# A change to a kernel

A Trainium2 kernel in raw Bass. Each change is traced through the code before it is run; then its result is given, and at the end why.

## The inputs

From the reference program:

~~~python
D_MODEL = 1024
BATCH = 1
SEQ = 1024
DEPTH = 1
DEC_BATCH = 1
DEC_SEQ = 256
PAST_LEN = 128
GRID_W = 64
N_HEADS_NA = 8
HEAD_DIM = 64
NA_WIDTH = N_HEADS_NA * HEAD_DIM
NA_KH = 8
NA_KW = 16
N_FOURIER_GROUPS = 4
FOURIER_GROUP_DIM = 128
FOURIER_WIDTH = N_FOURIER_GROUPS * FOURIER_GROUP_DIM
IN_WIDTH = 3 * NA_WIDTH + FOURIER_WIDTH + 2 * D_MODEL
SPLITS = (NA_WIDTH, 2 * NA_WIDTH, 3 * NA_WIDTH, 3 * NA_WIDTH + FOURIER_WIDTH,
          3 * NA_WIDTH + FOURIER_WIDTH + D_MODEL)
N_EXPERTS = 16
EXPERT_FF = 2048
EC_CAPACITY_FACTOR = 2
RMS_EPS = 1e-6
kernel_name = "hybrid_na_fnet_ec_encoder"
_drawn_inputs = setup_inputs
def setup_inputs(seed: int = 0) -> dict:
    key = jax.random.key(seed)
    ks = jax.random.split(key, 16)
    f32 = jnp.float32
    nrm = lambda k, shape, s: jax.random.normal(k, shape, f32) * s
    return {
        "x_prompt": nrm(ks[0], (BATCH, SEQ, D_MODEL), 1.0),
        "x_sample": nrm(ks[1], (DEC_BATCH, DEC_SEQ, D_MODEL), 1.0),
        "norm1_g": 1.0 + nrm(ks[2], (DEPTH, D_MODEL), 0.02),
        "w_in": nrm(ks[3], (DEPTH, D_MODEL, IN_WIDTH), D_MODEL ** -0.5),
        "q_norm_g": 1.0 + nrm(ks[4], (DEPTH, HEAD_DIM), 0.02),
        "k_norm_g": 1.0 + nrm(ks[5], (DEPTH, HEAD_DIM), 0.02),
        "rpb": nrm(ks[6], (DEPTH, N_HEADS_NA, 2 * NA_KH - 1, 2 * NA_KW - 1), 0.5),
        "w_na_out": nrm(ks[7], (DEPTH, NA_WIDTH, D_MODEL), NA_WIDTH ** -0.5),
        "w_fourier": nrm(ks[8], (DEPTH, FOURIER_WIDTH, D_MODEL), FOURIER_WIDTH ** -0.5),
        "w_out": nrm(ks[9], (DEPTH, D_MODEL, D_MODEL), D_MODEL ** -0.5),
        "norm2_g": 1.0 + nrm(ks[10], (DEPTH, D_MODEL), 0.02),
        "w_router": nrm(ks[11], (DEPTH, D_MODEL, N_EXPERTS), D_MODEL ** -0.5),
        "w_gate_e": nrm(ks[12], (DEPTH, N_EXPERTS, D_MODEL, EXPERT_FF), D_MODEL ** -0.5),
        "w_up_e": nrm(ks[13], (DEPTH, N_EXPERTS, D_MODEL, EXPERT_FF), D_MODEL ** -0.5),
        "w_down_e": nrm(ks[14], (DEPTH, N_EXPERTS, EXPERT_FF, D_MODEL), EXPERT_FF ** -0.5),
    }
def setup_inputs(seed=0):
    import zlib
    import numpy as np
    out = dict(_drawn_inputs(seed))
    spreads = {}
    factors = {'norm1_g': 4.265, 'q_norm_g': 7.334, 'k_norm_g': 8.0, 'norm2_g': 3.862}
    for name, (base, spread) in spreads.items():
        noise = np.random.default_rng([zlib.crc32(name.encode()), seed]).standard_normal(out[name].shape)
        drawn = base * np.exp(spread * noise) if base else spread * noise
        out[name] = __import__('jax').numpy.asarray(drawn.astype(out[name].dtype))
    for name, factor in factors.items():
        out[name] = (out[name] * factor).astype(out[name].dtype)
    return out
~~~

## The kernel

This version passes the check below. Parts that the changes do not touch are left out, as marked.

~~~python
from contextlib import ExitStack
import concourse.bass as bass
import concourse.mybir as mybir
import numpy as np
F32 = mybir.dt.float32
F32R = mybir.dt.float32r
BF16 = mybir.dt.bfloat16
U32 = mybir.dt.uint32
ALU = mybir.AluOpType
ACT = mybir.ActivationFunctionType
AX = mybir.AxisListType
P = 128
D = 1024
KT = D // P
S_PROMPT, S_SAMPLE = 1024, 256
TOK = S_PROMPT + S_SAMPLE
NT = TOK // P
PT_TILES = S_PROMPT // P
CHUNKS = [(0, 512), (512, 512), (1024, 256)]
BANK = 512
GRID = 64
HEADS, DH = 8, 64
NA = HEADS * DH
KH, KW = 8, 16
FG, FD = 4, 128
F_COL = 3 * NA
GA_COL = F_COL + FG * FD
GF_COL = GA_COL + D
IN_W = GF_COL + D
EXPERTS, FF = 16, 2048
FT = FF // P
CAP_P = 2 * S_PROMPT // EXPERTS
CAP_S = 2 * S_SAMPLE // EXPERTS
CAP = CAP_P + CAP_S
EPS = 1e-6
MASKED = -1e30
S_ROWS = S_SAMPLE // GRID
S_BIAS = 2 * S_ROWS - 2
RPB_H, RPB_W = 2 * KH - 1, 2 * KW - 1
ROWS = S_PROMPT // GRID
TILE_COLS = P // ROWS
NEAR = 3 * TILE_COLS
PAD_H = 2 * ROWS - 1
PAD = PAD_H * RPB_W
BIAS_LOADS = 2 * TILE_COLS + 4
BRANCH_BANKS = (6, 7, 0, 1, 2, 3)
AHEAD = 4
V_BANKS = (3, 0, 1)
LISTS, HALF = 3, S_PROMPT // 2
A_TILES = 5
A_SLOTS = 3
F0_BANKS = (6, 7, 2)
P_SLOTS = 6
SKEW = 2 * GRID - 1
# ... lines 55 to 60 stand in the diff
    return (2 * (v // 4) + v % 2, v // 2 % 2) if v < 16 else (8 + (v - 16) // 2, v % 2)
def ahead(step):
    return [2 * step + LEAD, 2 * step + LEAD + 1] if step < 8 else [step + 8 + LEAD]
def attention_tiles():
    tiles = []
    last = S_PROMPT // P - 1
    for i in range(S_PROMPT // P):
        lo, hi = max(i - 1, 0), min(i + 1, last)
        tiles.append((lo, hi - lo + 1, "all" if i == 0 else "edge" if i == last else "inner"))
    for r in range(0, S_SAMPLE // GRID, 2):
        tiles.append((PT_TILES, 2, r))
    return tiles
TILES = attention_tiles()
X_PARTS = ((6, 0, 3), (7, 3, 3), (6, 6, 2))
D_FIRST = FT - 4
X_STEPS = (6, 7)
Y_BANKS = ((0, 1), (6, 7))
GU_PAIRS = 3
DOWN_BANKS = (2, 3, 4, 5)
def turns_of(j):
    return range(j - 5, j - 4) if 5 <= j < 11 else range(2 * j - 16, 2 * j - 14) if j >= 11 else range(0)
def build(nc, x, g1, w_in, q_g, k_g, rpb, w_na, w_fo, w_out, g2, w_r, w_g, w_u, w_d,
          dft_c, pos_c, pos_s, spos_c, spos_s, col_mask, y):
    ctx = ExitStack()
    with ctx:
        def sem(name):
            return ctx.enter_context(nc.semaphore(name))
# ... lines 88 to 124 left out
        H0 = region(0)
        hx_lo = {2: put("hx_lo2", [P, KT, S_SAMPLE], F32R)}
        ofT_s_at = region(0)
        ofT_s = put("ofT_s", [P, FG, S_SAMPLE])
        onaT_s_at = region(0)
        onaT_s = put("onaT_s", [P, NA // P, S_SAMPLE])
        lo_at = [region(0)]
        hx_lo[0] = put("hx_lo0", [P, KT, BANK], F32R)
        lo_at.append(region(0))
        hx_lo[1] = put("hx_lo1", [P, KT, BANK], F32R)
        ofT_at = region(0)
        ofT_p = put("ofT_p", [P, FG, S_PROMPT])
        onaT_at = region(0)
        onaT_p = put("onaT_p", [P, NA // P, S_PROMPT])
        Z0 = cursor[0]
        Z = [Z0]
        def z(name, shape, dt=F32):
            t = at(name, shape, Z[0], dt)
            Z[0] += -(-(2 if dt == BF16 else 4) * int(np.prod(shape[1:])) // 32) * 32
            return t
        x_in = [z(f"x_in{u}", [P, D]) for u in range(A_TILES)]
        xn_a = [z(f"xn_a{u}", [P, D]) for u in range(3)]
        junk_a = z("junk_a", [P, D])
        a_end = Z[0]
        Z[0] = Z0
        fT = [z(f"fT{u}", [P, TOK]) for u in range(2)]
        f_sum = z("f_sum", [P, 2, 4, P])
# ... lines 152 to 158 stand in the diff
        dft_sb = z("dft_sb", [P, 2 * FD])
        dft_i = z("dft_i", [P, 2, 2 * FD])
        parts_at = Z[0]
        f_w = [z(f"f_w{u}", [P, KT, FD]) for u in range(2)]
        f_hi = [z(f"f_hi{u}", [P, KT, FD], F32R) for u in range(2)]
        f_lo = [z(f"f_lo{u}", [P, KT, FD], F32R) for u in range(2)]
        f_end = Z[0]
        Z[0] = onaT_at
        raw_c = z("raw_c", [P, S_PROMPT])
        raw_s = z("raw_s", [P, S_PROMPT])
        pos_t = z("pos_t", [P, 2, RADIX, P])
        assert Z[0] <= Z0
        g_row = at("g_row", [P, D], onaT_s_at)
        clear_at = Z[0] = Z0 + F_END
        raw_near = z("raw_near", [P, 2, ROWS, NEAR])
        raw_sample = z("raw_sample", [P, 2, S_BIAS, GRID])
        rpb_wide = at("rpb_wide", [HEADS, PAD], clear_at)
        row_mask_1 = z("row_mask_1", [ROWS, ROWS])
        Z[0] = clear_at + 7 * 1024
        h_raw = z("h_raw", [P, KT, P])
        free_at = Z[0]
        hx_hi = {c: z(f"hx_hi{c}", [P, KT, CHUNKS[c][1]], F32R) for c in (0, 2)}
        tail_at = Z[0]
        o_rows = [z(f"o_rows{u}", [P, P]) for u in range(2)]
        assert Z[0] <= nc.sbuf_usable_end
        Z[0] = Z0
        qkvT = z("qkvT", [P, 3, TOK])
# ... lines 186 to 189 left out
        p_at = Z[0]
# ... lines 191 to 196 left out
        assert Z[0] <= parts_at
        Z[0] = parts_at
        w_high = [z(f"w_high{n}", [P, KT, P], F32R) for n in range(3)]
        w_low = [z(f"w_low{n}", [P, KT, P], F32R) for n in range(3)]
        assert Z[0] == f_end
        hi1_at = Z[0]
        hx_hi[1] = z("hx_hi1", [P, KT, CHUNKS[1][1]], F32R)
        assert Z[0] <= clear_at
        m_raw = [at(f"m_raw{u}", [P, KT, P], parts_at + 4 * KT * P * (2 + 3 * u)) for u in range(2)]
        Z[0] = clear_at
# ... lines 207 to 210 left out
        assert Z[0] <= free_at
        Z[0] = Z0
        mT = [z(f"mT{c}", [P, KT, BANK]) for c in range(2)]
        mT.append(at("mT2", [P, KT, S_SAMPLE], Z[0] - 4 * KT * S_SAMPLE))
        route_at = Z[0]
        Z[0] += 4 * KT * S_SAMPLE
        sig = [[z(f"sig{u}{n}", [P, BANK]) for n in range(2)] for u in range(2)]
        assert Z[0] <= parts_at
        branch_in = [[t[:, :, CHUNKS[c][0]:CHUNKS[c][0] + BANK] for t in (onaT_p, ofT_p)] for c in range(2)]
        branch_in.append([onaT_s[:, :, :], ofT_s[:, :, :]])
        lo_p = [at("onaT_lo_p", [P, 4, S_PROMPT], onaT_at, F32R), at("ofT_lo_p", [P, 4, S_PROMPT], ofT_at, F32R)]
        lo_s = [at("onaT_lo_s", [P, 4, S_SAMPLE], onaT_s_at, F32R), at("ofT_lo_s", [P, 4, S_SAMPLE], ofT_s_at, F32R)]
# ... lines 223 to 225 left out
        for c, start in enumerate((Z0 + 4 * KT * BANK, lo_at[0], Z0)):
# ... lines 227 to 229 left out
        w_out_sb = [at(f"w_out_sb{h}", [P, 4, D], a) for h, a in enumerate((lo_at[1], ofT_at))]
        w_out_lo = [at(f"w_out_lo{h}", [P, 4, D], a, F32R) for h, a in enumerate((lo_at[1], ofT_at))]
        w_out_hi = [at(f"w_out_hi{h}", [P, 4, D], a, F32R) for h, a in enumerate((hi1_at, onaT_at))]
# ... lines 233 to 239 left out
        Z[0] = route_at
        exp_tok = z("exp_tok", [P, NT, EXPERTS])
        aff_tok = z("aff_tok", [P, PT_TILES, EXPERTS])
        aff_tok_s = z("aff_tok_s", [P, NT - PT_TILES, EXPERTS])
# ... lines 244 to 246 left out
        aff_s = z("aff_s", [EXPERTS, S_SAMPLE])
# ... lines 248 to 256 left out
        assert Z[0] <= route_at + 4 * KT * S_SAMPLE
        Z[0] = H0
        raw = [at(f"raw{s}", [P, KT * 512], H0 + 4 * KT * 512 * place) for s, place in enumerate((0, 2, 3, 1))]
        Z[0] += RAW_SLOTS * 4 * KT * 512
# ... lines 261 to 264 left out
        assert Z[0] <= Z0
        w_hi = [z(f"w_hi{s}", [P, KT * 256], F32R) for s in range(UNIT_SLOTS)]
        w_lo = [z(f"w_lo{s}", [P, KT * 256], BF16) for s in range(UNIT_SLOTS)]
        assert Z[0] <= Z0 + 4 * (KT * TOK + KT * D)
# ... lines 269 to 276 left out
        lows_at = Z[0]
# ... lines 278 to 281 left out
        assert Z[0] <= nc.sbuf_usable_end
        ps = ctx.enter_context(nc.psum_tensor("ps", [P, 8 * BANK], F32))
        def bank(b, n=BANK, parts=slice(0, P), first=0):
            return ps[parts, b * BANK + first:b * BANK + first + n]
# ... lines 286 to 288 left out
        def hx_hi_tile(t):
            c = t // 4
            first = P * t - CHUNKS[c][0]
            return hx_hi[c][:, :, first:first + P]
        def hx_lo_tile(t):
            c = t // 4
            first = P * t - CHUNKS[c][0]
            return hx_lo[c][:, :, first:first + P]
# ... lines 297 to 300 left out
        def m_tile(t, k0, kn):
            c = t // 4
            first = P * t - CHUNKS[c][0]
            return mT[c][:, k0:k0 + kn, first:first + P]
        def proj_bank(j, cn):
            return bank(5 + j if j < 3 else 2 + j if j < 6 else j - 6, cn)
        def by_columns(n, c):
            if c == 2:
                return qkvT[:, n, S_PROMPT:TOK]
            half = ROWS // 2
            return qkvT[:, n, 0:S_PROMPT].rearrange("p (c r) -> p r c", r=ROWS)[:, half * c:half * c + half, :]
# ... lines 312 to 318 left out
        eps_ready = sem("eps_ready")
        g1_loaded = sem("g1_loaded")
        g_tr = sem("g_tr")
        g_ready = sem("g_ready")
        const_ready = sem("const_ready")
        small_loaded = sem("small_loaded")
        pad_ready = sem("pad_ready")
        pad_loaded = sem("pad_loaded")
        skew_stored = sem("skew_stored")
        mask_loaded = sem("mask_loaded")
        a_loaded = [sem(f"a_loaded{u}") for u in range(A_TILES)]
        a_stat = sem("a_stat")
        a_norm = sem("a_norm")
        a_tr = sem("a_tr")
        a_high = sem("a_high")
        a_out = sem("a_out")
        f_high = sem("f_high")
        f_wsplit = sem("f_wsplit")
        dft_loaded = sem("dft_loaded")
        f_tables = sem("f_tables")
        f_signed = sem("f_signed")
        f_turned = sem("f_turned")
        f_loaded = [sem(f"f_loaded{u}") for u in range(2)]
        f_first = sem("f_first")
        f_split = sem("f_split")
        f_proj = sem("f_proj")
        f_copied = sem("f_copied")
        f_chan = sem("f_chan")
        f_mixed = sem("f_mixed")
        f_pos = sem("f_pos")
        f_out = sem("f_out")
        h_loaded = sem("h_loaded")
        b_loaded = sem("b_loaded")
        b_step = sem("b_step")
        h_proj = sem("h_proj")
        h_sq = sem("h_sq")
        h_sqh = sem("h_sqh")
        h_sql = sem("h_sql")
        h_ss = sem("h_ss")
        h_ln = sem("h_ln")
        h_rinv = sem("h_rinv")
        h_qk = sem("h_qk")
        h_vT = sem("h_vT")
        h_vtr = sem("h_vtr")
        h_v = sem("h_v")
        s_ready = sem("s_ready")
        s_added = sem("s_added")
        p_exp = sem("p_exp")
        p_rec = sem("p_rec")
        o_scaled = sem("o_scaled")
        o_turned = sem("o_turned")
        p_tr = sem("p_tr")
        p_copied = sem("p_copied")
        pv_done = sem("pv_done")
        o_out = sem("o_out")
        m_raw_loaded = [sem(f"m_raw_loaded{u}") for u in range(2)]
        m_w_loaded = [sem(f"m_w_loaded{u}") for u in range(2)]
        h_high = sem("h_high")
# ... lines 377 to 450 left out
        def raw_half(v):
            c, half = place_of(v)
            n = 256 if v < 16 else 128
            return raw[c % RAW_SLOTS][:, :].rearrange("p (k n) -> p k n", n=2 * n)[:, :, n * half:n * half + n]
# ... lines 455 to 463 left out
        def _(sp):
            ts = bass.ts
            def f_load(g):
                sp.dma_start(f_w[g % 2][:, :, :], w_in[:, F_COL + g * FD:F_COL + (g + 1) * FD]
# ... lines 468 to 479 left out
            sp.dma_start(raw_c[:, :], pos_c[0:P, :]).then_inc(f_tables, 16)
            sp.dma_start(raw_s[:, :], pos_s[0:P, :]).then_inc(f_tables, 16)
            sp.dma_start(spos_c_sb[:, :, :], spos_c.rearrange("(k p) n -> p k n", p=P)).then_inc(f_tables, 16)
            sp.dma_start(spos_s_sb[:, :, :], spos_s.rearrange("(k p) n -> p k n", p=P)).then_inc(f_tables, 16)
            sp.dma_start(g2_sb[:, :], g2).then_inc(small_loaded, 16)
            for n, g in enumerate((q_g, k_g)):
                for half in range(2):
                    sp.dma_start(qk_g[DH * half:DH * half + DH, n:n + 1], g.rearrange("(p o) -> p o", o=1))\
                      .then_inc(small_loaded, 16)
            sp.dma_start(wr_sb[:, :, :], w_r.rearrange("(k p) e -> p k e", p=P)).then_inc(small_loaded, 16)
            for g in range(2, FG):
# ... lines 491 to 495 left out
            def bias_loads(hp):
# ... lines 497 to 502 left out
                for hh in range(2):
                    for ri in range(2):
                        rows = skew[bass.ds((hp * 2 + hh) * RPB_H + (KH - S_ROWS + 1 - ri), S_BIAS), :, :]
                        src = bass.AP(rows.tensor, rows.offset + (GRID - 1),
                                      [[SKEW - 1, GRID], [GRID * SKEW, S_BIAS], [1, GRID]])
                        sp.dma_start(raw_sample[GRID * ri:GRID * ri + GRID, hh, :, :], src).then_inc(b_loaded, 16)
# ... lines 509 to 573 left out
            for t in range(PT_TILES):
# ... lines 575 to 578 left out
            load_residual(PT_TILES + 1)
# ... lines 580 to 585 left out
            for t in range(PT_TILES, NT):
# ... lines 587 to 617 left out
        def _(pool):
# ... lines 619 to 649 left out
            pool.wait_ge(f_proj, 3 * FG)
# ... lines 651 to 683 left out
            pool.wait_ge(f_out, 3 * FG)
# ... lines 685 to 765 left out
                pool.indirect_dma_start(y, bass.IndirectOffsetOnAxis(idx_scatter[0:CAP_S, 1:2], 0),
                                        ye_s[:, :], None, compute_op=ALU.add).then_inc(scattered, 16)
            pool.wait_ge(scattered, 32 * EXPERTS)
        @block.scalar
        def _(act):
            act.preload_act_table_set("natural_log_exp_and_others")
            act.wait_ge(eps_ready, 1)
            def inv_rms(step, n, src, u, length):
                act.wait_ge(step, n + 1)
                act.activation(lnv[:, u:u + 1], src, ACT.Ln, bias=eps[:, 0:1], scale=1.0 / length)\
                   .then_inc(step, 1)
                act.wait_ge(step, n + 2)
                act.activation(rstd[:, u:u + 1], lnv[:, u:u + 1], ACT.Exp, scale=-0.5).then_inc(step, 1)
            def statistics(t):
                u = t % A_TILES
                act.wait_ge(a_loaded[u], t // A_TILES * 16 + 16)
                act.activation(junk_a[:, :], x_in[u][:, :], ACT.Square, accum_out=ss[:, u:u + 1]).then_inc(a_stat, 1)
                inv_rms(a_stat, t * 3, ss[:, u:u + 1], u, D)
            def tokens_high(t):
                act.wait_ge(a_tr, t + 1)
                act.activation(hx_hi_tile(t), a_slot(t), ACT.Copy).then_inc(a_high, 1)
            def f_weight_high(g):
                act.wait_ge(f_loaded[g % 2], g // 2 * 16 + 16)
                if g >= 2:
                    act.wait_ge(f_proj, 3 * (g - 1))
                act.activation(f_hi[g % 2][:, :, :], f_w[g % 2][:, :, :], ACT.Copy).then_inc(f_high, 1)
            def f_copies(g):
# ... lines 793 to 799 stand in the diff
                statistics(t)
                if t >= 2:
                    tokens_high(t - 2)
                if t == 3:
                    f_weight_high(0)
            for t in (NT - 2, NT - 1):
                tokens_high(t)
            f_weight_high(1)
# ... lines 808 to 816 stand in the diff
                f_copies(g)
            with act.Fori(0, HEADS // 2) as hp:
                def rinv_of(j):
                    cn = CHUNKS[j % 3][1]
                    act.wait_ge(h_ss, hp * 6 + (j + 1))
                    if j >= 2:
                        act.wait_ge(h_qk, hp * 6 + (j - 1))
                    act.activation(rinv[j % 2][:, 0:cn], bank(3 + j % 2, cn), ACT.Ln, bias=eps[:, 0:1],
                                   scale=1.0 / DH).then_inc(h_ln, 1)
                    act.wait_ge(h_ln, hp * 6 + (j + 1))
                    act.activation(rinv[j % 2][:, 0:cn], rinv[j % 2][:, 0:cn], ACT.Exp, scale=-0.5)\
                       .then_inc(h_rinv, 1)
                def exponent(j):
                    nk = TILES[j // 2][1] * P
                    act.wait_ge(s_added, hp * 20 + (j + 1))
                    u = j % P_SLOTS
                    act.activation(p_sb[u][:, 0:nk], p_sb[u][:, 0:nk], ACT.Exp, scale=-1.0,
                                   bias=neg_max[:, u:u + 1], accum_out=row_sum[:, u:u + 1])\
                       .then_inc(p_exp, 1)
                for j in range(9):
                    c0, cn = CHUNKS[j % 3]
                    if j == 8:
                        for n in range(2):
                            exponent(n)
                    act.wait_ge(h_proj, hp * 9 + (j + 1))
                    if j < 6:
                        if j >= 2:
                            act.wait_ge(h_ss, hp * 6 + (j - 1))
                        act.activation(sq[j % 2][:, 0:cn], proj_bank(j, cn), ACT.Square).then_inc(h_sq, 1)
                        act.wait_ge(h_sq, hp * 6 + (j + 1))
                        act.activation(sq_hi[j % 2][:, 0:cn], sq[j % 2][:, 0:cn], ACT.Copy).then_inc(h_sqh, 1)
                    else:
                        act.activation(by_columns(2, j % 3), as_rows(proj_bank(j, cn), j % 3), ACT.Copy)\
# ... lines 850 to 854 left out
                def copied(j):
# ... lines 856 to 859 left out
                    act.activation(pT[j % 4][:, 0:blocks, :],
                                   bank(2 + j % 2, blocks * P).rearrange("p (k n) -> p k n", n=P),
                                   ACT.Copy).then_inc(p_copied, 1)
# ... lines 863 to 869 left out
            def split_high(c, u):
# ... lines 871 to 874 left out
                act.activation(branch_hi[c][u][:, :, :], branch_in[c][u], ACT.Copy).then_inc(part_high, 1)
# ... lines 876 to 881 left out
            def gate_high(q, u):
                act.wait_ge(m_raw_loaded[u], 16 * q + 16)
                act.wait_ge(m_gate, 2 * (q - 1) + u + 1)
                act.activation(w_high[u][:, :, :], m_raw[u][:, :, :], ACT.Copy).then_inc(m_high, 1)
            def branch_high(q, u):
                act.wait_ge(m_w_loaded[u], 16 * q + 16)
                act.activation(m_w_hi[u][:, :, :], m_w[u][:, :, :], ACT.Copy).then_inc(m_w_high, 1)
# ... lines 889 to 902 left out
            for n in range(KT):
                act.wait_ge(wout_loaded[n], 16)
                act.activation(w_out_hi[n // 4][:, n % 4, :], w_out_sb[n // 4][:, n % 4, :], ACT.Copy)\
# ... lines 906 to 913 left out
            for t in range(PT_TILES):
# ... lines 915 to 921 left out
            act.activation(exp_tok[:, 0:PT_TILES, :], log_tok[:, 0:PT_TILES, :], ACT.Exp).then_inc(r_exp, 1)
# ... lines 923 to 932 left out
            for t in range(PT_TILES, NT):
                token_norm(t)
            act.wait_ge(r_shifted, 2)
            act.activation(exp_tok[:, PT_TILES:NT, :], log_tok[:, PT_TILES:NT, :], ACT.Exp).then_inc(r_exp, 1)
            act.preload_act_table(ACT.Silu)
            def high_part(e, v, first=False):
# ... lines 939 to 941 left out
                if not first:
                    wait_consumed(act, e, v - UNIT_SLOTS)
                act.activation(unit(w_hi, w), raw_half(w), ACT.Copy).then_inc(hi_ready, 1)
            act.wait_ge(o_mm, NT)
            for v in range(LEAD):
                high_part(0, v, first=True)
            def token_high(n):
                act.wait_ge(x_out, 3 * n + 3)
                act.activation(x_hl[:, :, 0, :], x_f[:, :, :], ACT.Copy).then_inc(x_hi_ready, 1)
                act.activation(x_b[:, :, :], x_f[:, :, :], ACT.Copy).then_inc(x_b_ready, 1)
            token_high(0)
            for e in range(EXPERTS):
                def low_sums(j):
# ... lines 955 to 958 left out
                    act.activation(lows[j % 2][:, :, :], gate_up(b)[:, :, CAP:2 * CAP], ACT.Copy)\
# ... lines 960 to 965 left out
                def act_high(pair):
                    act.wait_ge(act_f_ready, e * FT + (2 * pair + 2))
                    act.activation(act_b[:, 2 * pair:2 * pair + 2, :], act_f[pair % 2][:, :, :], ACT.Copy)
                    act.activation(act_hl[:, 2 * pair:2 * pair + 2, 0, :], act_f[pair % 2][:, :, :], ACT.Copy)\
                       .then_inc(act_hi_ready, 1)
                def y_lows(d):
# ... lines 972 to 974 left out
                    act.activation(y_low[d % 2][:, :], bank(DOWN_BANKS[d % 4], CAP, first=CAP), ACT.Copy)\
# ... lines 976 to 1000 left out
        def _(dve):
# ... lines 1002 to 1005 left out
            def times_gain(out, src, gain, inner):
                return dve.tensor_tensor(out, src, gain.rearrange("p (k o) -> p k o", o=1)
                                         .broadcast_to([P, gain.shape[1], inner]), ALU.mult)
            dve.memset(head_ones[:, :], 0.0).then_inc(ones_cleared, 1)
            for half in range(2):
                a = DH * half
# ... lines 1012 to 1020 left out
                dve.wait_ge(a_stat, t * 3 + 3)
                dve.scalar_tensor_tensor(xn_a[t % A_SLOTS][:, :], x_in[u][:, :], rstd[:, u:u + 1], g_row[:, :],
                                         ALU.mult, ALU.mult).then_inc(a_norm, 1)
            def tokens_low(t):
                dve.wait_ge(a_high, t + 1)
                dve.tensor_tensor(hx_lo_tile(t), a_slot(t), hx_hi_tile(t).bitcast(F32), ALU.subtract)\
                   .then_inc(a_out, 1)
            def f_weight_low(g):
                dve.wait_ge(f_high, g + 1)
                dve.tensor_tensor(f_lo[g % 2][:, :, :], f_w[g % 2][:, :, :], f_hi[g % 2][:, :, :].bitcast(F32),
                                  ALU.subtract).then_inc(f_wsplit, 1)
            for t in range(NT):
                norm(t)
                if t >= 2:
                    tokens_low(t - 2)
                if t == 3:
                    f_weight_low(0)
            for t in (NT - 2, NT - 1):
                tokens_low(t)
            f_weight_low(1)
            dve.wait_ge(dft_loaded, 16)
            c_part, s_part = dft_sb[:, 0:FD], dft_sb[:, FD:2 * FD]
            for n in range(2):
                sign = 1.0 - 2.0 * n
                dve.tensor_scalar(dft_i[:, n, 0:FD], s_part, sign, None, ALU.mult).then_inc(f_signed, 1)
                dve.tensor_scalar(dft_i[:, n, FD:2 * FD], c_part, -sign, None, ALU.mult).then_inc(f_signed, 1)
            def butterflies(g):
# ... lines 1048 to 1054 stand in the diff
                dve.wait_ge(f_first, g * 6 + 2)
                dve.tensor_tensor(f_pair[:, 0, :, :], f_sum[:, 0, 0:2, :], f_sum[:, 0, 2:4, :], ALU.add)\
                   .then_inc(f_first, 1)
                dve.tensor_tensor(f_pair[:, 1, :, :], f_sum[:, 0, 0:2, :], f_sum[:, 0, 2:4, :], ALU.subtract)\
                   .then_inc(f_first, 1)
                dve.tensor_tensor(f_odd[:, 0, :], f_sum[:, 1, 1, :], f_sum[:, 1, 3, :], ALU.subtract)\
                   .then_inc(f_first, 1)
                dve.tensor_tensor(f_odd[:, 1, :], f_sum[:, 1, 1, :], f_sum[:, 1, 3, :], ALU.add)\
                   .then_inc(f_first, 1)
                dve.wait_ge(f_first, g * 6 + 6)
                dve.tensor_tensor(f_part[:, 0, :], f_pair[:, 0, 0, :], f_pair[:, 0, 1, :], ALU.add).then_inc(f_split, 1)
                dve.tensor_tensor(f_part[:, 1, :], f_pair[:, 0, 0, :], f_pair[:, 0, 1, :], ALU.subtract)\
                   .then_inc(f_split, 1)
                dve.tensor_copy(f_part[:, 2:4, :], f_pair[:, 1, :, :]).then_inc(f_split, 1)
                for n, scale in enumerate((SQRT_HALF, -SQRT_HALF)):
                    dve.scalar_tensor_tensor(f_part[:, 4 + n, :], f_odd[:, 0, :], scale, f_sum[:, 1, 0, :],
                                             ALU.mult, ALU.add).then_inc(f_split, 1)
# ... lines 1072 to 1092 stand in the diff
                if g + 2 < FG:
                    f_weight_low(g + 2)
                if g + 1 < FG:
                    butterflies(g + 1)
                f_outs(g)
            dve.wait_ge(small_loaded, 16 * 6)
            dve.tensor_scalar(qk_g[:, 0:1], qk_g[:, 0:1], DH ** -0.5, None, ALU.mult).then_inc(const_ready, 1)
            dve.wait_ge(const_ready, CONSTS)
            with dve.Fori(0, HEADS // 2) as hp:
                def squares_low(j):
                    cn = CHUNKS[j % 3][1]
                    dve.wait_ge(h_sqh, hp * 6 + (j + 1))
                    if j >= 2:
                        dve.wait_ge(h_ss, hp * 6 + (j - 1))
                    dve.tensor_tensor(sq_lo[j % 2][:, 0:cn], sq[j % 2][:, 0:cn], sq_hi[j % 2][:, 0:cn].bitcast(F32),
                                      ALU.subtract).then_inc(h_sql, 1)
                squares_low(0)
                for j in range(6):
                    n = j // 3
                    c0, cn = CHUNKS[j % 3]
                    if j + 1 < 6:
                        squares_low(j + 1)
                    dve.wait_ge(h_rinv, hp * 6 + (j + 1))
                    dve.scalar_tensor_tensor(by_columns(n, j % 3), as_rows(proj_bank(j, cn), j % 3), qk_g[:, n:n + 1],
                                             as_rows(rinv[j % 2][:, 0:cn], j % 3), ALU.mult, ALU.mult)\
                       .then_inc(h_qk, 1)
                def value_rows(c):
# ... lines 1120 to 1123 left out
                def bias_of(j):
# ... lines 1125 to 1131 left out
                    first = S_ROWS - 2 - kind
                    return bias_sample[:, j % 2, first:first + S_ROWS, :]
                def add_bias(j):
# ... lines 1135 to 1141 left out
                    dve.tensor_tensor_reduce(
                        out=p_sb[u][:, 0:nk], in0=bank(4 + j % 4, nk),
                        in1=bias_of(j).rearrange("p r c -> p (r c)"), scale=-1.0, scalar=3.0e38,
# ... lines 1145 to 1160 left out
                def attended(t):
                    dve.wait_ge(o_turned, hp * NT + (t + 2))
                    if t < PT_TILES:
                        out = onaT_p[:, bass.ds(hp, 1), :].rearrange("p o (r c) -> p (o c) r", c=GRID)\
                            [:, TILE_COLS * t:TILE_COLS * t + TILE_COLS, :]
                        src = bank(t % 2, P, first=P).rearrange("p (c r) -> p c r", r=ROWS)
                    else:
                        out = onaT_s[:, bass.ds(hp, 1), P * t - S_PROMPT:P * t - S_PROMPT + P]
                        src = bank(t % 2, P, first=P).rearrange("p (o n) -> p o n", o=1)
                    dve.tensor_scalar(out, src, 1.0, None, ALU.mult).then_inc(o_out, 1)
# ... lines 1171 to 1247 left out
            count = [0]
            slices = [0]
            def step(instruction):
                count[0] += 1
                instruction.then_inc(r_dve, 1)
                dve.wait_ge(r_dve, count[0])
# ... lines 1254 to 1263 left out
            def rounds(aff, top, first, last, cap):
                for k in range(8 * first, 8 * last, 8):
# ... lines 1266 to 1269 left out
                if 8 * last == cap:
                    dve.wait_ge(r_dve, count[0])
# ... lines 1272 to 1286 left out
            for t in range(PT_TILES):
                if 2 <= t + 2 < PT_TILES:
# ... lines 1289 to 1298 left out
            logits(PT_TILES - 2)
            gained(PT_TILES - 1)
            logits(PT_TILES - 1)
            shifted_logits(0, PT_TILES, 1)
# ... lines 1303 to 1311 left out
            for n, more in enumerate((2, 3, 3, 3, 3, 2)):
# ... lines 1313 to 1316 left out
            columns = bank(6, 4 * EXPERTS).rearrange("p (a n) -> p a n", n=2 * EXPERTS)
            dve.tensor_copy(half_2[:, :, :], columns[:, :, EXPERTS:2 * EXPERTS]).then_inc(r_half, 1)
            step(dve.tensor_copy(sought[:, :, :], columns[:, :, 0:EXPERTS]))
            for t in range(PT_TILES, NT):
# ... lines 1321 to 1324 left out
            for t in range(PT_TILES, NT):
# ... lines 1326 to 1333 left out
            for t in range(PT_TILES, NT):
                residual(t)
                normed(t)
            for t in range(PT_TILES, NT):
                gained(t)
                logits(t)
            shifted_logits(PT_TILES, NT - PT_TILES, 2)
            dve.tensor_tensor(aff_tok_s[:, :, :], exp_tok[:, PT_TILES:NT, :], over_experts(r_sum[:, PT_TILES:NT]),
                              ALU.mult).then_inc(r_aff, 1)
            dve.wait_ge(r_tr, 4)
            step(dve.tensor_copy(aff_s[:, :], bank(0, S_SAMPLE, slice(0, EXPERTS))))
# ... lines 1345 to 1361 left out
            def gated_rows(e, half):
                p, q = Y_BANKS[half]
                cols = slice(BANK * half, BANK * half + BANK)
                dve.wait_ge(y_tr, e * KT + (4 * half + 4))
# ... lines 1366 to 1371 left out
            for e in range(EXPERTS):
# ... lines 1373 to 1384 left out
                def act_low(pair):
                    pairs = slice(2 * pair, 2 * pair + 2)
                    dve.wait_ge(act_hi_ready, e * 8 + (pair + 1))
                    dve.tensor_tensor(act_hl[:, pairs, 1, :], act_f[pair % 2][:, :, :],
# ... lines 1389 to 1431 left out
        def _(pe):
            def product(out, pairs):
                for n, (lhsT, rhs) in enumerate(pairs):
                    op = pe.matmul(out, lhsT, rhs, start=n == 0, stop=n == len(pairs) - 1)
                return op
# ... lines 1437 to 1454 left out
                tokens = hx_lo[c][:, :, :] if n == 2 else hx_hi[c][:, :, :]
                for k in range(KT):
                    op = pe.matmul(bank(c if g else F0_BANKS[c], cn), weights[:, k, :], tokens[:, k, :],
                                   start=n == 0 and k == 0, stop=n == 2 and k == KT - 1)
                return op
            def f_project(g):
                pe.wait_ge(f_wsplit, g + 1)
                for c in range(len(CHUNKS)):
                    pe.wait_ge(f_copied, g * 3 + (c - 2))
                    for n in range(3):
                        op = f_pass(g, c, n)
                    op.then_inc(f_proj, 1)
            for t in range(NT):
                turned_tokens(t)
                if t == 5:
                    pe.wait_ge(g_ready, 1)
                    pe.wait_ge(f_wsplit, 1)
                    pe.wait_ge(a_out, 4)
                if 5 <= t < 8:
                    op = f_pass(0, 0, t - 5)
                if t == 7:
                    op.then_inc(f_proj, 1)
            for c in (1, 2):
                pe.wait_ge(a_out, (0, 8, NT)[c])
                for n in range(3):
                    op = f_pass(0, c, n)
# ... lines 1481 to 1519 stand in the diff
                if g + 1 < FG:
# ... lines 1521 to 1527 stand in the diff
                return product(out, [(w_high[n][:, k, :], high[:, k, :]) for k in range(KT)]
                               + [(w_high[n][:, k, :], low[:, k, :]) for k in range(KT)]
                               + [(w_low[n][:, k, :], high[:, k, :]) for k in range(KT)])
            pe.wait_ge(const_ready, CONSTS)
            with pe.Fori(0, HEADS // 2) as hp:
                def sum_squares(j):
                    cn = CHUNKS[j % 3][1]
                    pe.wait_ge(h_sql, hp * 6 + (j + 1))
                    if j >= 2:
                        pe.wait_ge(h_ln, hp * 6 + (j - 1))
                    product(bank(3 + j % 2, cn), [(pair_ones[:, :], part[j % 2][:, 0:cn]) for part in (sq_hi, sq_lo)])\
                        .then_inc(h_ss, 1)
                def values(c):
                    c0, cn = CHUNKS[c]
                    pe.wait_ge(h_vT, hp * 3 + max(c + 1, 2))
                    for t in range(cn // P):
                        op = pe.transpose(bank(V_BANKS[c], P, first=P * t), qkvT[:, 2, c0 + P * t:c0 + P * t + P],
                                          ident[:, :])
                    op.then_inc(h_vtr, 1)
                for j in range(8):
                    c0, cn = CHUNKS[j % 3]
                    if 3 <= j < 6:
                        pe.wait_ge(h_qk, hp * 6 + (j - 2))
# ... lines 1551 to 1557 stand in the diff
                    if 1 <= j < 7:
                        sum_squares(j - 1)
                def scores(j):
                    t, hh = j // 2, j % 2
                    first, blocks, _ = TILES[t]
                    part = slice(DH * hh, DH * hh + DH)
                    if j >= 4:
                        pe.wait_ge(s_added, hp * 20 + (j - 3))
                    pe.matmul(bank(4 + j % 4, P * blocks), qkvT[part, 0, P * t:P * t + P],
                              qkvT[part, 1, P * first:P * (first + blocks)], start=True, stop=True).then_inc(s_ready, 1)
                def transposed(j):
                    pe.wait_ge(p_exp, hp * 20 + (j + 1))
                    if j >= 2:
                        pe.wait_ge(p_copied, hp * 20 + (j - 1))
                    if j == 1:
                        pe.wait_ge(h_v, hp * 3 + 1)
                    for k in range(TILES[j // 2][1]):
                        op = pe.transpose(bank(2 + j % 2, P, first=P * k), p_sb[j % P_SLOTS][:, P * k:P * k + P],
                                          ident[:, :])
                    op.then_inc(p_tr, 1)
                def attend(j):
                    t, hh = j // 2, j % 2
                    first, blocks, _ = TILES[t]
                    cols = slice(DH * hh, DH * hh + DH)
                    pe.wait_ge(p_copied, hp * 20 + (j + 1))
                    if j == 0:
                        pe.wait_ge(h_v, hp * 3 + 3)
                    if t >= 2:
                        pe.wait_ge(o_out, hp * NT + t)
                    product(bank(t % 2, DH, first=DH * hh),
                            [(pT[j % 4][:, k, :], v_tok[:, first + k, cols]) for k in range(blocks)])\
                        .then_inc(pv_done, 1)
                def turned(t):
                    pe.wait_ge(o_scaled, hp * NT + (t + 1))
                    pe.transpose(bank(t % 2, P, first=P), o_rows[t % 2][:, :], ident[:, :]).then_inc(o_turned, 1)
# ... lines 1593 to 1620 left out
            def branch_sums(q, u):
# ... lines 1622 to 1628 left out
                product(bank(branch_bank(q, u), CHUNKS[c][1]),
# ... lines 1630 to 1632 left out
            def project(t):
# ... lines 1634 to 1637 left out
                for k in range(KT):
# ... lines 1639 to 1641 left out
                    for n, (tokens, weights) in enumerate(passes):
                        for half in range(2):
                            op = pe.matmul(bank(2 * u + half), tokens[u][:, k, :],
                                           weights[k // 4][:, k % 4, BANK * half:BANK * half + BANK],
# ... lines 1646 to 1656 left out
            def route(t):
                u = t % 2
                pe.wait_ge(o_h2, t + 1)
                product(bank(4 + 2 * u, EXPERTS),
# ... lines 1661 to 1666 left out
            for t in range(PT_TILES):
# ... lines 1668 to 1673 left out
            pe.wait_ge(o_x1, PT_TILES)
            gate_sums(q, 0)
            route(PT_TILES - 2)
            turn(PT_TILES - 1)
            gate_sums(q, 1)
            route(PT_TILES - 1)
            pe.wait_ge(o_logc, PT_TILES)
            for u in range(2):
                branch_sums(q, u)
            for q in range(2 * KT + 1, 3 * KT):
# ... lines 1684 to 1690 left out
                if q == 3 * KT - 1:
                    pe.wait_ge(r_top, 1)
                    for n, src in enumerate((top_p[0], top_p[2])):
                        op = pe.transpose(bank(6, 2 * EXPERTS, first=2 * EXPERTS * n), src[:, :],
# ... lines 1695 to 1705 left out
            for t in range(PT_TILES, NT):
                project(t)
            for t in range(PT_TILES, NT):
# ... lines 1709 to 1711 left out
            for a in range(NT - PT_TILES):
# ... lines 1713 to 1715 left out
            for n, src in enumerate((top_s[0], top_s[2])):
                op = pe.transpose(bank(1, EXPERTS, slice(0, CAP_S), EXPERTS * n), src[:, :],
                                  ident[0:EXPERTS, 0:EXPERTS])
            op.then_inc(r_tr, 1)
            def expert_turn(n, i):
# ... lines 1721 to 1730 left out
                if sample:
                    pe.transpose(bank(b, P, first=col), xg_s[:, P * k:P * k + P], ident[:, :])
                else:
                    op = pe.transpose(bank(b, P, first=col + CAP_S), xg_p[:, P * k:P * k + P], ident[:, :])
# ... lines 1735 to 1762 left out
            def back(e, d):
# ... lines 1764 to 1767 left out
                pe.transpose(bank(p, P, first=col), yT[d % 2][:, CAP_S:CAP], ident[:, :])
# ... lines 1769 to 1832 left out
def dft_tables():
    def angles(n):
        return 2.0 * np.pi * (np.outer(np.arange(n), np.arange(n)) % n) / n
    a = angles(FD)
    tables = [np.concatenate([np.cos(a), np.sin(a)], 1)]
    for n in (S_PROMPT, S_SAMPLE):
        norm = 1.0 / np.sqrt(n * FD)
# ... lines 1840 to 1870 left out
~~~

## The check

Each version is built for the chip and then run in the instruction-level simulator with its race detector on. The run must end, and the outputs must be finite and agree with the reference within bounds. A version can fail by a data race, a semaphore race, a deadlock, NaN or inf, wrong values, a read of memory that it has not written, or a refusal by the build. The simulator fills memory that was never written with NaN and refuses most reads of bytes that still belong to an earlier tile.

## Change 1, to the kernel above

~~~diff
--- before.py
+++ after.py
@@ -55,6 +55,9 @@
 RADIX = PT_TILES
 SQRT_HALF = 0.5 ** 0.5
 F_END = 88 * 1024
+F_SLOTS = RADIX // 2 + 1
+F_PAIRS = ((F_SLOTS, F_SLOTS + 1), (0, 1), (2, 3), (4,))
+F_MIXED = (1, 3, 5, 6)
 CHUNKS_E, UNITS = 12, 24
 RAW_SLOTS, UNIT_SLOTS, LEAD = 4, 6, 4
 def place_of(v):
@@ -152,7 +155,9 @@
         f_pair = z("f_pair", [P, 2, 2, P])
         f_odd = z("f_odd", [P, 2, P])
         f_part = z("f_part", [P, RADIX, P])
-        f_mix = [z(f"f_mix{u}", [P, NT, 2 * FD]) for u in range(2)]
+        mix_end = Z[0] + 2 * 4 * NT * 2 * FD
+        f_mix = [z(f"f_mix{u}", [P, F_SLOTS + 2, 2, FD + 1]) for u in range(2)]
+        Z[0] = mix_end
         assert a_end <= Z[0]
         spos_c_sb = z("spos_c_sb", [P, NT - PT_TILES, S_SAMPLE])
         spos_s_sb = z("spos_s_sb", [P, NT - PT_TILES, S_SAMPLE])
@@ -793,7 +798,7 @@
                 for c, (c0, cn) in enumerate(CHUNKS):
                     act.wait_ge(f_proj, g * 3 + (c + 1))
                     if g >= 2:
-                        act.wait_ge(f_chan, g * 5 - 5)
+                        act.wait_ge(f_chan, len(F_PAIRS) * (g - 1))
                     act.activation(fT[g % 2][:, c0:c0 + cn], bank(c if g else F0_BANKS[c], cn), ACT.Copy)\
                        .then_inc(f_copied, 1)
             for t in range(NT):
@@ -808,9 +813,13 @@
             f_copies(0)
             f_weight_high(2)
             act.wait_ge(f_tables, 16 * 4)
-            for half, table in enumerate((raw_c, raw_s)):
-                act.activation(pos_t[:, half, :, :], table[:, :].rearrange("p (b a) -> p a b", a=RADIX), ACT.Copy)\
+            def turned_table(half, table, a0, a1, sign):
+                act.activation(pos_t[:, half, a0:a1, :],
+                               table[:, :].rearrange("p (b a) -> p a b", a=RADIX)[:, a0:a1, :], ACT.Copy, scale=sign)\
                    .then_inc(f_turned, 1)
+            turned_table(0, raw_c, 0, RADIX, 1.0)
+            turned_table(1, raw_s, 0, F_SLOTS, 1.0)
+            turned_table(1, raw_s, F_SLOTS, RADIX, -1.0)
             f_copies(1)
             f_weight_high(3)
             for g in range(2, FG):
@@ -1048,7 +1057,7 @@
                 parts = fT[g % 2][:, 0:S_PROMPT].rearrange("p (t n) -> p t n", n=P)
                 dve.wait_ge(f_copied, g * 3 + 2)
                 if g >= 1:
-                    dve.wait_ge(f_chan, g * 5)
+                    dve.wait_ge(f_chan, len(F_PAIRS) * g)
                 dve.tensor_tensor(f_sum[:, 0, :, :], parts[:, 0:4, :], parts[:, 4:8, :], ALU.add).then_inc(f_first, 1)
                 dve.tensor_tensor(f_sum[:, 1, :, :], parts[:, 0:4, :], parts[:, 4:8, :], ALU.subtract)\
                    .then_inc(f_first, 1)
@@ -1072,21 +1081,23 @@
                     dve.scalar_tensor_tensor(f_part[:, 6 + n, :], f_odd[:, 1, :], scale, f_sum[:, 1, 2, :],
                                              ALU.mult, ALU.add).then_inc(f_split, 1)
             def f_mixes(g):
-                for pair in range(NT // 2):
-                    dve.wait_ge(f_chan, g * 5 + (pair + 1))
+                for pair, slots in enumerate(F_PAIRS):
+                    src = bank(3 + pair % 2, 2 * FD * len(slots)).rearrange("p (t h n) -> p t h n", h=2, n=FD)
+                    dve.wait_ge(f_chan, g * len(F_PAIRS) + (pair + 1))
                     if g >= 2 and pair == 0:
                         dve.wait_ge(f_pos, g * 3 - 3)
-                    dve.tensor_copy(f_mix[g % 2][:, 2 * pair:2 * pair + 2, :],
-                                    bank(3 + pair % 2).rearrange("p (t n) -> p t n", n=2 * FD))\
-                       .then_inc(f_mixed, 1)
+                    dve.tensor_copy(f_mix[g % 2][:, slots[0]:slots[-1] + 1, :, 0:FD], src).then_inc(f_mixed, 1)
+                    if pair in (1, 2):
+                        dve.tensor_copy(f_mix[g % 2][:, slots[0]:slots[-1] + 1, :, FD:FD + 1], src[:, :, :, 0:1])\
+                           .then_inc(f_mixed, 1)
             def f_outs(g):
+                dve.wait_ge(f_pos, g * 3 + 1)
+                dve.tensor_copy(ofT_s[:, g, :], bank(7, S_SAMPLE)).then_inc(f_out, 1)
                 for half in range(2):
-                    dve.wait_ge(f_pos, g * 3 + (half + 1))
+                    dve.wait_ge(f_pos, g * 3 + (half + 2))
                     dve.tensor_copy(ofT_p[:, g, :].rearrange("p (b a) -> p a b", a=RADIX)
                                     [:, 4 * half:4 * half + 4, :],
                                     bank(5 + half).rearrange("p (a b) -> p a b", b=P)).then_inc(f_out, 1)
-                dve.wait_ge(f_pos, g * 3 + 3)
-                dve.tensor_copy(ofT_s[:, g, :], bank(7, S_SAMPLE)).then_inc(f_out, 1)
             butterflies(0)
             for g in range(FG):
                 f_mixes(g)
@@ -1481,39 +1492,48 @@
                 op.then_inc(f_proj, 1)
             def f_channels(g):
                 straight, plus, minus = dft_sb[:, :], dft_i[:, 0, :], dft_i[:, 1, :]
-                real = [(f_part[:, 0, :],), (f_part[:, 4, :], f_part[:, 6, :], minus),
-                        (f_part[:, 2, :], f_part[:, 3, :], minus), (f_part[:, 5, :], f_part[:, 7, :], plus),
-                        (f_part[:, 1, :],), (f_part[:, 5, :], f_part[:, 7, :], minus),
-                        (f_part[:, 2, :], f_part[:, 3, :], plus), (f_part[:, 4, :], f_part[:, 6, :], plus)]
-                samples = [(fT[g % 2][:, P * t:P * t + P],) for t in range(PT_TILES, NT)]
-                for pair in range(NT // 2):
+                sources = [(f_part[:, 0, :],), (f_part[:, 4, :], f_part[:, 6, :], minus),
+                           (f_part[:, 2, :], f_part[:, 3, :], minus), (f_part[:, 5, :], f_part[:, 7, :], plus),
+                           (f_part[:, 1, :],)]
+                sources += [(fT[g % 2][:, P * t:P * t + P],) for t in range(PT_TILES, NT)]
+                for pair, slots in enumerate(F_PAIRS):
                     if pair == 0:
+                        pe.wait_ge(f_copied, g * 3 + 3)
+                        if g:
+                            pe.wait_ge(f_mixed, F_MIXED[3] * (g - 1) + F_MIXED[2])
+                    if pair == 1:
                         pe.wait_ge(f_split, g * 7 + 7)
-                        pe.wait_ge(f_copied, g * 3 + 3)
-                    if g or pair >= 2:
-                        pe.wait_ge(f_mixed, g * 5 + (pair - 1))
-                    for slot in (2 * pair, 2 * pair + 1):
-                        src = (real + samples)[slot]
+                        if g:
+                            pe.wait_ge(f_mixed, F_MIXED[3] * g)
+                    if pair >= 2:
+                        pe.wait_ge(f_mixed, F_MIXED[3] * g + F_MIXED[pair - 2])
+                    for n, slot in enumerate(slots):
+                        src = sources[slot]
                         terms = [(src[0], straight)] + ([(src[1], src[2])] if len(src) > 1 else [])
-                        op = product(bank(3 + pair % 2, 2 * FD, first=2 * FD * (slot % 2)), terms)
+                        op = product(bank(3 + pair % 2, 2 * FD, first=2 * FD * n), terms)
                     op.then_inc(f_chan, 1)
             def f_positions(g):
                 mix = f_mix[g % 2]
-                pe.wait_ge(f_mixed, g * 5 + 5)
+                def columns(a, n):
+                    if a < F_SLOTS:
+                        return mix[:, a, n, 0:FD]
+                    return mix[:, RADIX - a, n, FD:0:-1]
+                pe.wait_ge(f_mixed, F_MIXED[3] * g + F_MIXED[0])
+                if g >= 1:
+                    pe.wait_ge(f_out, g * 3 - 2)
+                product(bank(7, S_SAMPLE),
+                        [(mix[:, F_SLOTS + t, n, 0:FD], table[:, t, :])
+                         for t in range(NT - PT_TILES) for n, table in enumerate((spos_c_sb, spos_s_sb))])\
+                    .then_inc(f_pos, 1)
                 for half in range(2):
+                    pe.wait_ge(f_mixed, F_MIXED[3] * g + F_MIXED[2 + half])
                     if g >= 1:
-                        pe.wait_ge(f_out, g * 3 + (half - 2))
+                        pe.wait_ge(f_out, g * 3 + (half - 1))
                     for b in range(4):
                         a = 4 * half + b
                         op = product(bank(5 + half, P, first=P * b),
-                                     [(mix[:, a, FD * n:FD * n + FD], pos_t[:, n, a, :]) for n in range(2)])
+                                     [(columns(a, n), pos_t[:, n, a, :]) for n in range(2)])
                     op.then_inc(f_pos, 1)
-                if g >= 1:
-                    pe.wait_ge(f_out, g * 3)
-                product(bank(7, S_SAMPLE),
-                        [(mix[:, t, FD * n:FD * n + FD], table[:, t - PT_TILES, :])
-                         for t in range(PT_TILES, NT) for n, table in enumerate((spos_c_sb, spos_s_sb))])\
-                    .then_inc(f_pos, 1)
             pe.wait_ge(f_signed, 4)
             pe.wait_ge(dft_loaded, 16)
             for g in range(FG):
@@ -1521,7 +1541,7 @@
                     f_project(g + 1)
                 f_channels(g)
                 if g == 0:
-                    pe.wait_ge(f_turned, 2)
+                    pe.wait_ge(f_turned, 3)
                 f_positions(g)
             def three_passes(out, c, n):
                 high, low = hx_hi[c][:, :, :], hx_lo[c][:, :, :]
@@ -1551,7 +1571,7 @@
                     if j == 6:
                         pe.wait_ge(o_out, hp * NT + 1)
                     if j < 3:
-                        pe.wait_ge(f_out, 3 * FG - 2 + j)
+                        pe.wait_ge(f_out, 3 * FG - (1, 0, 2)[j])
                     if j % 3 == 0:
                         pe.wait_ge(h_split, hp * 3 + (j // 3 + 1))
                     three_passes(proj_bank(j, cn), j % 3, j // 3).then_inc(h_proj, 1)
~~~

### Trace

**Step 1. The hunks in order.**
- Constants: `F_SLOTS = 5`, `F_PAIRS = ((5, 6), (0, 1), (2, 3), (4,))`, `F_MIXED = (1, 3, 5, 6)`.
- `f_mix[u]` goes from [P, 10, 256] to [P, 7, 2, 129]; the cursor is restored through `mix_end`.
- ACT `f_copies`: the `f_chan` wait goes from 5(g-1) to 4(g-1).
- ACT tables: `pos_t` is filled by three Copies, the third with scale -1.0; `f_turned` reaches 3.
- DVE `butterflies`: waits for `f_chan` 4g.
- DVE `f_mixes`: four pairs in banks 3 and 4, plus an edge column copied for pairs 1 and 2. `f_outs`: bank 7 is read first.
- PE `f_channels`: seven sources. `f_positions`: samples first, then mirrored columns for a = 5 to 7.
- PE: waits for `f_turned` 3, and the `f_out` waits before the first head projections become 11, 12, 10.

**Step 2. Space.** One `f_mix` takes 4·7·2·129 = 7224 bytes, rounded to 7232; two take 14464. `mix_end` is Z + 2·4·10·256 = Z + 20480, exactly the old advance. Everything after it keeps its address, so `assert a_end <= Z[0]` and the parts and F_END layout are unchanged.

**Step 3. Is the mirror right as algebra?** With C even and S odd in channel frequency, straight = [C, S], plus = [S, -C], minus = [-S, C].
- Old a=5 was (part5, part7, minus) = [P5·C - P7·S, P5·S + P7·C]. Slot 3 is (5, 7, plus) = [P5·C + P7·S, P5·S - P7·C]. At -k slot 3 reads [P5·C - P7·S, -(P5·S + P7·C)]: first half equal, second half negated.
- Old a=6 was (2, 3, plus) and slot 2 is minus; at -k it gives [P2·C + P3·S, -(P2·S - P3·C)], the same relation.
- Old a=7 was (4, 6, plus) and slot 1 is minus: same form.

The negation must sit in the sine table for a = 5..7. `turned_table(1, raw_s, F_SLOTS, RADIX, -1.0)` puts it there, and the cosine half stays at 1.0 over 0..7. ACTIVATE computes func(scale·in + bias), so Copy with -1.0 negates.

**Step 4. Indices of the mirror.** `mix[:, RADIX - a, n, FD:0:-1]` reads 128, 127, ..., 1: 128 values. Output column 0 needs frequency 0, held at index 128 by the edge copy `src[:, :, :, 0:1]`; column 1 needs 127. Slots used are 3, 2, 1. Edge copies run for pairs 1 and 2, so slots 0 to 3. Slot 4 and sample slots 5 and 6 lack index 128, but `columns` takes 0:FD for a < 5 and the sample product uses 0:FD. No unwritten byte is read.

**Step 5. Operand shapes.** Main copy output: [258,2],[129,2],[1,128] after the partition dim; the source is 512 contiguous fp32 of one bank. Pair 3 has `len(slots)` 1, giving bank(4, 256). Both are SBUF writes from PSUM by VectorE, which is legal.

Is a stationary operand with step -1 legal? The Trainium skill's TensorE page gives the column steps fast weight load accepts as -1,023 to 1,024, so a negative column step is encodable; fp32 does not use that mode. Alignment is 4 bytes (129·4 = 516). Whether the slicing code accepts `FD:0:-1` is not printed; that stays a residual risk.

**Step 6. Count of `f_mixed`.** Per group: pair 0 gives 1, pair 1 gives 2 (3), pair 2 gives 2 (5), pair 3 gives 1 (6). That equals F_MIXED. The increments all come from VectorE, a strict FIFO, attached to the copies.

**Step 7. Banks 3 and 4 under PE.**
- g=0: pair 0 writes bank 3 after `f_copied` 3. Could an activation tile still be read there? Chunk 2 of projection 0 waited for `a_out` NT, the last low-half read, which follows `a_high`. Pair 1 writes bank 4 after `f_split` 7 (3+2+2 = 7). Pair 2 rewrites bank 3 after `f_mixed` 1, pair 3 rewrites bank 4 after 3, past both reads of pair 1.
- g=1: pair 0 waits for 6·0+5 = 5, past both pair 2 reads of bank 3; pair 1 waits for 6, past pair 3.
- g=3: 17, 18, 19, 21 for the four pairs, the same events.

**Step 8. `f_mix` reuse.** `f_mixes(2)` pair 0 waits for `f_pos` 3, the last product of group 0; g=3 waits for 6. Later writes of the group follow in DVE order.

**Step 9. Positions.** Samples wait for 6g+1, so slots 5 and 6 exist. Half 0 waits for 6g+5: slots 0 to 3. Half 1 waits for 6g+6: slot 4, and the edges of 1 to 3 came by 5. Output banks: bank 7 waits for `f_out` 3g-2 (new first copy of g-1), bank 5 for 3g-1, bank 6 for 3g. For g=1 that is 1, 2, 3. For g=0, banks 6 and 7 were `F0_BANKS`, released by `f_copied` 3; bank 5 is behind the earlier `a_out` wait. DVE `f_outs` waits 3g+1 for bank 7, then 3g+2 and 3g+3, matching PE order.

**Step 10. Source reuse.** `f_copies(2)` overwrites fT[0] after `f_chan` 4: all of group 0's channel reads, of which those of pairs 1 to 3 followed `f_split` 7, so the butterflies' reads of fT are past too. g=3 waits for 8. `butterflies(1)` overwrites `f_part` after `f_chan` 4, the four pairs of group 0. Pair 0 lost the `f_split` wait, but it reads only fT samples, covered by `f_copied` 3g+3.

**Step 11. Any cycle?** PE: project(1), channels(0), positions(0), project(2). DVE: butterflies(0), mixes(0), weight low 2, butterflies(1), outs(0), mixes(1). positions(0) needs `f_turned` 3, which ACT issues after f_copies(0) and `f_weight_high(2)` (`f_proj` 3). butterflies(1) needs `f_copied` 5, fed by `f_proj` 5 from project(1), and `f_chan` 4. channels(1) needs `f_split` 14, made before outs(0). positions(1) needs `f_out` 1..3 from outs(0), before mixes(1). No loop; the last group asks `f_chan` 16 and `f_mixed` 24, the totals.

**Step 12. Handover to the heads.** `proj_bank` 0, 1, 2 are banks 5, 6, 7. Final `f_out` values: 10 frees bank 7, 11 bank 5, 12 bank 6. The waits 12-(1,0,2)[j] give 11, 12, 10: each matches. ACT writes over the Fourier area only after `h_proj`, which follows all PE position products in order. Pool's `f_out` 12 keeps its meaning.

**Step 13. Unseen lines.** Left-out parts of SP and Pool might name `f_chan` or `f_mixed`; no printed unchanged line of theirs does. Nothing is concluded from them.

**Step 14. Weighing.** No printed line yields a fault. The riskiest new access is the reversed stationary read `FD:0:-1`; its bytes are closed by the pair 1 and 2 edge copies and `F_MIXED[3] * g + F_MIXED[3]` before half 1. The change should pass, with a build refusal of the negative slice the main alternative.

Verdict before the run: it passes the check (chance of passing: 84 in 100).

### Result

The version was refused by the build.

~~~text
AssertionError: matmul: the stationary operand (lhsT) lowers to [[1806, 128], [-1, 128]], whose free dimension has a negative step; the compiler back end reads the stationary operand back to front, so lhsT cannot be reversed (the compiler back end: "RHS AP cannot have negative stride")
  line 1442, in build: @block.tensor
  line 1545, in _: f_positions(g)
  line 1534, in f_positions: op = product(bank(5 + half, P, first=P * b),
  line 1446, in product: op = pe.matmul(out, lhsT, rhs, start=n == 0, stop=n == len(pairs) - 1)
~~~

## Trying a fix

The message gives the stationary operand as [[1806, 128], [-1, 128]]: partition pitch 7·2·129 = 1806 and a free step of -1 over 128 columns. The build refuses that reversal. It comes from the change's `mix[:, RADIX - a, n, FD:0:-1]`, which `f_positions` passes as lhsT for a = 5, 6, 7, in half 1. A repair must give those products forward bytes in the order 0, 127, ..., 1, while keeping the five channel slots and the negated sine table. The copies out of PSUM are the place: VectorE can reverse slots 1 to 3 into slots 7 to 9, one copy for columns 1 to 127 and one for column 0. Pairs 1 and 2 then count three increments each, so `F_MIXED` becomes (1, 4, 7, 8). No other printed matmul reverses its stationary operand.

~~~diff
--- before.py
+++ after.py
@@ -58,5 +58,5 @@
 F_SLOTS = RADIX // 2 + 1
 F_PAIRS = ((F_SLOTS, F_SLOTS + 1), (0, 1), (2, 3), (4,))
-F_MIXED = (1, 3, 5, 6)
+F_MIXED = (1, 4, 7, 8)
 CHUNKS_E, UNITS = 12, 24
 RAW_SLOTS, UNIT_SLOTS, LEAD = 4, 6, 4
@@ -157,5 +157,5 @@
         f_part = z("f_part", [P, RADIX, P])
         mix_end = Z[0] + 2 * 4 * NT * 2 * FD
-        f_mix = [z(f"f_mix{u}", [P, F_SLOTS + 2, 2, FD + 1]) for u in range(2)]
+        f_mix = [z(f"f_mix{u}", [P, F_SLOTS + 5, 2, FD]) for u in range(2)]
         Z[0] = mix_end
         assert a_end <= Z[0]
@@ -1089,5 +1089,10 @@
                     dve.tensor_copy(f_mix[g % 2][:, slots[0]:slots[-1] + 1, :, 0:FD], src).then_inc(f_mixed, 1)
                     if pair in (1, 2):
-                        dve.tensor_copy(f_mix[g % 2][:, slots[0]:slots[-1] + 1, :, FD:FD + 1], src[:, :, :, 0:1])\
+                        low = max(slots[0], 1)
+                        first, last = F_SLOTS + 1 + low, F_SLOTS + 2 + slots[-1]
+                        skip = low - slots[0]
+                        dve.tensor_copy(f_mix[g % 2][:, first:last, :, 1:FD], src[:, skip:len(slots), :, FD - 1:0:-1])\
+                           .then_inc(f_mixed, 1)
+                        dve.tensor_copy(f_mix[g % 2][:, first:last, :, 0:1], src[:, skip:len(slots), :, 0:1])\
                            .then_inc(f_mixed, 1)
             def f_outs(g):
@@ -1518,5 +1523,5 @@
                     if a < F_SLOTS:
                         return mix[:, a, n, 0:FD]
-                    return mix[:, RADIX - a, n, FD:0:-1]
+                    return mix[:, F_SLOTS + 1 + RADIX - a, n, 0:FD]
                 pe.wait_ge(f_mixed, F_MIXED[3] * g + F_MIXED[0])
                 if g >= 1:
~~~

Every position product now has a stationary step of +1. Slots 9, 8, 7 serve a = 5, 6, 7. Two `f_mix` tiles of 4·10·2·128 = 10240 bytes end exactly at `mix_end`. All printed `f_mixed` waits use `F_MIXED`, so each PSUM bank stays held until its three copies are done; the total becomes 32. The remaining risks are VectorE's reversed read of PSUM, a left-out wait on `f_mixed`, and numerical or race faults hidden by the refusal. Chance of passing: 87 in 100.

The patched version passed the check.

The run confirms that the mirrored slots 7 to 9 build, free of races and with values in bounds; the patched version was not run on a chip. The patch cures the fault. The forecast's "its three copies" holds for pairs 1 and 2; pairs 0 and 3 have one. Given up are the in-place mirrored read and the smaller `f_mix`, and half 0 waits for the mirror copies of pairs 1 and 2, which it never reads, as in change 1 it waited for their edge copies.

## Why change 1 failed

The builder allows no negative free step on the stationary operand of a matmul without `perf_mode`, as here; the rule comes from the message. `product` passes the first of each pair to `pe.matmul` as `lhsT`, and `columns(a, n)` stands first. Building stopped at the first mirrored call: group 0, half 1, a = 5, n = 0. The straight columns of a = 0 to 4 had passed before it. Before the change all eight frequencies were computed forwards in `f_channels`, so nothing had to be reversed.

On a chip. The build refuses this version, so no program exists and nothing reaches a chip.

The trace in hindsight. Step 5 went wrong. It asked the right question, "Is a stationary operand with step -1 legal?", and answered that "a negative column step is encodable". The Trainium skill gives -1,023 to 1,024 as a condition of fast weight load on its TensorE page, a mode that step 5 itself says fp32 does not use. It is no statement that the build accepts such an operand, so the range could not settle the question. Step 5 then placed the remaining risk in whether slicing accepts `FD:0:-1`, which it did. Step 14's "No printed line yields a fault" is false for the same reason, since the printed `FD:0:-1` is the fault; step 14 did name a refusal of the negative slice as the main alternative. The mirror algebra of step 3, which the patched version keeps, holds. Step 9's claim that bank 5 is free through the earlier `a_out` wait rests on slot lines that are left out.

To carry over. When a change feeds a matmul a reversed slice, find out whether it is `lhsT`, since this builder refuses a negative free step there in a matmul without `perf_mode`, as these are. A step range stated for fast weight load does not show that the operand is accepted.
